# A change to a kernel

A Trainium2 kernel in Tile. Each change is traced through the code before it is run; then its result is given, and at the end why.

## The inputs

From the reference program:

~~~python
D_MODEL = 1024
BATCH = 1
SEQ = 256
DEPTH = 2
CTX_LEN = 256
GRID_W = 64
MLA_HEADS = 8
MLA_NOPE = 64
MLA_ROPE = 32
MLA_V = 64
MLA_QK = MLA_NOPE + MLA_ROPE
Q_LORA = 768
KV_LORA = 256
NA_HEADS = 8
NA_DIM = 64
NA_KH = 8
NA_KW = 16
D_FF = 4 * D_MODEL
N_BRANCH = 2
ROPE_BASE = 10000.0
ROPE_PAIRS = MLA_ROPE // 4
EPS = 1e-6
Q_BLOCK = 128
OFF_CQ = N_BRANCH * D_MODEL
OFF_CKV = OFF_CQ + Q_LORA
OFF_KR = OFF_CKV + KV_LORA
OFF_NA = OFF_KR + MLA_ROPE
IN_COLS = OFF_NA + 3 * NA_HEADS * NA_DIM
kernel_name = "hybrid_mla_natten_dit_trunk"
_drawn_inputs = setup_inputs
def setup_inputs(seed: int = 0) -> dict:
    key = jax.random.key(seed)
    ks = jax.random.split(key, 24)
    L = DEPTH
    gain = lambda k, n: 1.0 + _normal(k, (L, n), 0.1)
    return {
        "x": _normal(ks[0], (BATCH, SEQ, D_MODEL), 1.0),
        "c": _normal(ks[1], (BATCH, D_MODEL), 1.0),
        "ctx": _normal(ks[2], (BATCH, CTX_LEN, D_MODEL), 1.0),
        "c_ctx": _normal(ks[3], (D_MODEL,), 1.0),
        "w_ada": _normal(ks[4], (L, D_MODEL, 6 * D_MODEL), D_MODEL ** -0.5),
        "b_ada": _normal(ks[5], (L, 6 * D_MODEL), 0.02),
        "g_attn": gain(ks[6], D_MODEL),
        "w_in": _normal(ks[7], (L, D_MODEL, IN_COLS), D_MODEL ** -0.5),
        "g_qa": gain(ks[8], Q_LORA),
        "w_uq": _normal(ks[9], (L, Q_LORA, MLA_HEADS * MLA_QK), Q_LORA ** -0.5),
        "g_kva": gain(ks[10], KV_LORA),
        "w_ukv": _normal(ks[11], (L, KV_LORA, MLA_HEADS * (MLA_NOPE + MLA_V)), KV_LORA ** -0.5),
        "g_mla_q": gain(ks[12], MLA_QK),
        "g_mla_k": gain(ks[13], MLA_QK),
        "g_na_q": gain(ks[14], NA_DIM),
        "g_na_k": gain(ks[15], NA_DIM),
        "rpb": _normal(ks[16], (L, NA_HEADS, 2 * NA_KH - 1, 2 * NA_KW - 1), 0.1),
        "w_mla_o": _normal(ks[17], (L, MLA_HEADS * MLA_V, D_MODEL), (MLA_HEADS * MLA_V) ** -0.5),
        "w_na_o": _normal(ks[18], (L, NA_HEADS * NA_DIM, D_MODEL), (NA_HEADS * NA_DIM) ** -0.5),
        "w_out": _normal(ks[19], (L, D_MODEL, D_MODEL), D_MODEL ** -0.5),
        "g_mlp": gain(ks[20], D_MODEL),
        "w_ff1": _normal(ks[21], (L, D_MODEL, D_FF), D_MODEL ** -0.5),
        "w_ff2": _normal(ks[22], (L, D_FF, D_MODEL), D_FF ** -0.5),
    }
def setup_inputs(seed=0):
    import zlib
    import numpy as np
    out = dict(_drawn_inputs(seed))
    spreads = {}
    factors = {'g_attn': 3.37,
     'g_qa': 8.0,
     'g_kva': 3.461,
     'g_mla_q': 8.0,
     'g_mla_k': 8.0,
     'g_na_q': 8.0,
     'g_na_k': 8.0,
     'rpb': 8.0}
    for name, (base, spread) in spreads.items():
        noise = np.random.default_rng([zlib.crc32(name.encode()), seed]).standard_normal(out[name].shape)
        drawn = base * np.exp(spread * noise) if base else spread * noise
        out[name] = __import__('jax').numpy.asarray(drawn.astype(out[name].dtype))
    for name, factor in factors.items():
        out[name] = (out[name] * factor).astype(out[name].dtype)
    return out
~~~

## The kernel

This version passes the check below. Parts that the changes do not touch are left out, as marked.

~~~python
from contextlib import ExitStack, nullcontext
import concourse.bass as bass
import concourse.tile as tile
from concourse import mybir
from concourse._compat import with_exitstack
F32 = mybir.dt.float32
F32R = mybir.dt.float32r
AF = mybir.ActivationFunctionType
ALU = mybir.AluOpType
AX = mybir.AxisListType.X
D = 1024
KD = 8
DEPTH = 2
LC = 256
LX = 256
TT = LC + LX
GW = 64
ROWS = LX // GW
NH = 8
NOPE = 64
RD = 32
HD = 64
QK = NOPE + RD
QL = 768
KVL = 256
DFF = 4096
OFF_CQ = 2 * D
OFF_CKV = OFF_CQ + QL
OFF_KR = OFF_CKV + KVL
OFF_NA = OFF_KR + RD
RW = 31
RPB = 15 * RW
EPS = 1e-6
NRAW, NHL, NTMP = 5, 3, 5
NG0 = (6, 8)
CQ = ((0,1,2),(3,4,5),())
NSP = (4, 4, 4)
QSC = float(QK) ** -0.5
NSC = float(HD) ** -0.5
@with_exitstack
def trunk(ctx: ExitStack, tc, t):
    nc = tc.nc
    PSUM = bass.MemoryType.PSUM
    const = ctx.enter_context(tc.tile_pool(name="const", bufs=1))
    wp = ctx.enter_context(tc.tile_pool(name="w", bufs=1))
    act = ctx.enter_context(tc.tile_pool(name="act", bufs=1))
    sp = ctx.enter_context(tc.tile_pool(name="sp", bufs=1))
    pp = ctx.enter_context(tc.tile_pool(name="pp", bufs=1, space=PSUM))
    BANKS = {"A": 2, "B": 3, "C": 2, "D": 1}
    def ps(tag):
        return pp.tile([128, 512], F32, tag="ps" + tag, name="ps" + tag, bufs=BANKS[tag])
    cyc = [0]
    def psx():
        cyc[0] += 1
        return ps("ABCBABC"[cyc[0] % 7])
    ident = const.tile([128, 128], F32, name="ident")
    nc.sync.dma_start(out=ident, in_=t["ident"])
    rev = const.tile([128, 128], F32, name="rev")
    wmask = const.tile([128, GW], F32, name="wmask")
    ropec = const.tile([128, 2, 2, RD], F32, name="ropec")
    ropeq = const.tile([128, DEPTH, 2, 2, RD], F32, name="ropeq")
    gqr = const.tile([128, DEPTH, RD], F32, name="gqr")
    gkr = const.tile([128, DEPTH, RD], F32, name="gkr")
    gcm = const.tile([QK, DEPTH], F32, name="gcm")
    gcn = const.tile([128, DEPTH], F32, name="gcn")
    def bc(ap2d):
        return bass.AP(tensor=ap2d.tensor, offset=ap2d.offset, ap=[[0, 128]] + list(ap2d.ap))
    ones = const.tile([128, 4], F32, name="ones")
# ... lines 69 to 72 left out
    m32 = const.tile([128, 128], F32, name="m32")
    mhalf = const.tile([128, 1], F32, name="mhalf")
    nc.vector.memset(mhalf, -0.5)
    NPR = 48 + 8 + 8 + 6 + 2
    prow = [const.tile([NPR, 128], F32, name=f"prow{l}") for l in range(DEPTH)]
    crow = const.tile([16, 128], F32, name="crow")
    pT = const.tile([128, DEPTH, NPR], F32, name="pT")
    cT = const.tile([128, 16], F32, name="cT")
    xT_d = tc.dram_tile([128, KD, TT], F32, name="xT_d")
    g_d = tc.dram_tile([128, 16, TT], F32, name="g_d")
    def mm3(out, sh, sl, mh, ml, first, last):
        nc.tensor.matmul(out, sh, mh, start=first, stop=False)
        nc.tensor.matmul(out, sh, ml, start=False, stop=False)
        nc.tensor.matmul(out, sl, mh, start=False, stop=last)
    def raw_tile():
        return wp.tile([128, 1024], F32, tag="raw", name="raw", bufs=NRAW)
    def hl_tile():
        hi = wp.tile([128, 1024], F32R, tag="whi", name="whi", bufs=NHL)
        lo = wp.tile([128, 1024], F32R, tag="wlo", name="wlo", bufs=NHL)
        return hi, lo
    def v3(tl, k, n):
        return tl[:, : k * n].rearrange("p (k n) -> p k n", k=k)
    def wraw(w, k0, kc, c0, cols, alt=None):
        raw = v3(alt() if alt else raw_tile(), kc, cols)
        nc.sync.dma_start(
            out=raw,
            in_=w[k0 * 128:(k0 + kc) * 128, c0:c0 + cols].rearrange("(k p) f -> p k f", p=128),
        )
        return raw
    def wsplit(src, k, n):
        hi, lo = hl_tile()
        hi, lo = v3(hi, k, n), v3(lo, k, n)
        nc.scalar.activation(out=hi, in_=src, func=AF.Copy)
        nc.vector.tensor_tensor(out=lo, in0=src, in1=hi.bitcast(F32), op=ALU.subtract)
        return hi, lo
    def proj_a(w, k0, kc, f0, nf, moves, cols, evac, bank=None):
        mh, ml = moves
        N = cols.stop - cols.start
        per = 8 // kc
        for f in range(0, nf, per):
            raw = wraw(w, k0, kc, (f0 + f) * 128, per * 128)
            h, lo = wsplit(raw, kc, per * 128)
            for j in range(per):
                fs = slice(j * 128, (j + 1) * 128)
                o = (ps(bank[(f + j) % len(bank)]) if bank else psx())[:, :N]
                for k in range(kc):
                    mm3(o, h[:, k, fs], lo[:, k, fs], mh(k)[:, cols], ml(k)[:, cols], k == 0, k == kc - 1)
                evac(f + j, o)
                flush()
                step()
    def proj_tail(w, k0, fs, moves, halves, evac, hook):
        mh, ml = moves
        hl = [wsplit(wraw(w, k0, 8, f * 128, 128), 8, 128) for f in fs]
        for s_, c in halves:
            for i, (f, (h, lo)) in enumerate(zip(fs, hl)):
                o = psx()[:, :c.stop - c.start]
                for k in range(8):
                    hook(s_, i, k)
                    mm3(o, h[:, k], lo[:, k], mh(k)[:, c], ml(k)[:, c], k == 0, k == 7)
                evac(f, s_, c, o)
    side = []
    def step(n=1):
        while n and side:
            if next(side[0], side) is side:
                side.pop(0)
            else:
                n -= 1
    def rsqrt(dst, src):
        n = 1
        for d in src.shape[1:]:
            n *= d
        e = mhalf[:, 0:1].to_broadcast([128, n])
        return nc.gpsimd.tensor_tensor(out=dst, in0=src, in1=e, op=ALU.pow)
    silu = const.tile([128, KD, 32], F32, name="silu")
    modT = [const.tile([128, 48, 2], F32, name=f"modT{l}") for l in range(DEPTH)]
    A1 = [const.tile([128, KD, 2], F32, name=f"A1_{l}") for l in range(DEPTH)]
    A2 = [const.tile([128, KD, 2], F32, name=f"A2_{l}") for l in range(DEPTH)]
    G1 = [const.tile([128, KD, 2], F32, name=f"G1_{l}") for l in range(DEPTH)]
    def mod_use(l, j, f, n, m, zs=(0, 1)):
        if j in (1, 4):
            go = 48 if j == 1 else 56
            A = (A1 if j == 1 else A2)[l]
            nc.vector.scalar_tensor_tensor(
                out=A[:, f:f + n, zs[0]:zs[-1] + 1], in0=m, scalar=1.0,
                in1=pT[:, l, go + f:go + f + n].unsqueeze(2).to_broadcast([128, n, len(zs)]),
                op0=ALU.add, op1=ALU.mult)
        if j == 2:
            nc.vector.tensor_scalar(out=G1[l][:, f:f + n, zs[0]:zs[-1] + 1], in0=m, scalar1=0.5, scalar2=None, op0=ALU.mult)
    def ada_unit(l, j, f, bank="C", alt=None, defer=False, n=2):
        c0 = j * 8 + f
        o = ps(bank)
        for r in range(2):
            raw = wraw(t["w_ada"][l], r * 4, 4, c0 * 128, n * 128, alt)
# ... lines 166 to 172 left out
        s = sp.tile([128, 256], F32, tag="ada", name="ada", bufs=2)
        nc.scalar.activation(out=s[:, :n * 128], in_=o[:, :n * 128], func=AF.Copy)
        def second():
            o2 = ps(bank)
            for b in range(n):
                nc.tensor.transpose(o2[:, b * 128:(b + 1) * 128], s[:, b * 128:(b + 1) * 128], ident)
            m = modT[l][:, c0:c0 + n, :]
            nc.vector.tensor_reduce(
                out=m, in_=o2[:, :n * 128].rearrange("p (b g z) -> p b z g", b=n, g=4)[:, :, 0:2, :],
                op=ALU.add, axis=AX,
            )
            nc.vector.tensor_tensor(
                out=m, in0=m, in1=pT[:, l, c0:c0 + n].unsqueeze(2).to_broadcast([128, n, 2]), op=ALU.add)
            mod_use(l, j, f, n, m)
        if not defer:
            return second()
        ada_late.append(second)
    ada_late = []
    def ada_side(parts, acc):
        for l, j, zs in parts:
            accs = [acc(z) for z in zs]
            for k in range(KD):
                raw = wraw(t["w_ada"][l], k, 1, j * D, D)[:, 0]
                for z, tiles in zip(zs, accs):
                    sc = silu[:, k, z:z + 1]
                    c = 0
                    for a in tiles:
                        w = a.shape[-1]
                        if k == 0:
                            nc.vector.tensor_scalar(out=a, in0=raw[:, c:c + w], scalar1=sc, scalar2=None, op0=ALU.mult)
                        else:
                            nc.vector.scalar_tensor_tensor(out=a, in0=raw[:, c:c + w], scalar=sc, in1=a,
# ... lines 205 to 207 left out
            red = sp.tile([128, 64], F32, tag="red", name="red", bufs=2)
            for i, (z, tiles) in enumerate(zip(zs, accs)):
                c = 0
                for a in tiles:
                    for h in range(0, a.shape[-1], 512):
                        b = sp.tile([128, TT], F32, tag="tmp", name="ada", bufs=NTMP)
# ... lines 214 to 219 left out
            o = ps("C")
            nc.tensor.matmul(o[:, :32 * n], m32, red[:, :32 * n], start=True, stop=True)
            m = modT[l][:, j * 8:j * 8 + 8, zs[0]:zs[-1] + 1]
            for q in range(4):
                qs = slice(32 * q, 32 * q + 32)
                nc.vector.tensor_tensor(
                    out=m[qs], in0=o[qs, :32 * n].rearrange("p (z c q) -> p q c z", z=n, q=4)[:, q],
                    in1=pT[qs, l, j * 8:j * 8 + 8].unsqueeze(2).to_broadcast([32, 8, n]), op=ALU.add)
            mod_use(l, j, 0, 8, m, zs)
            yield
    def r_tok(acc, T, col):
        nt = T // 128
        o = ps("D")
        for i in range(nt):
            nc.tensor.matmul(o[:, i:i + 1], acc[:, i * 128:(i + 1) * 128], ones[:, col:col + 1],
                             start=True, stop=True)
        ms = sp.tile([128, 4], F32, tag="ms", name="ms", bufs=2)
        nc.vector.tensor_scalar(out=ms[:, :nt], in0=o[:, :nt], scalar1=EPS, scalar2=None, op0=ALU.add)
        r = sp.tile([128, 4], F32, tag="rt", name="rt", bufs=4)
        rsqrt(r[:, :nt], ms[:, :nt])
        return r
    def r_bcast(r, T, bank="D"):
        o = ps(bank)
        for i in range(T // 128):
            nc.tensor.matmul(o[:, i * 128:(i + 1) * 128], r[:, i:i + 1].to_broadcast([128, 128]), ident,
                             start=True, stop=True)
        return o
    def sumsq_k(acc, k, xT, cols):
        if k == 0:
            nc.scalar.activation(out=acc[:, cols], in_=xT[:, k, cols], func=AF.Square)
            return
        sq = sp.tile([128, TT], F32, tag="tmp", name="sq", bufs=NTMP)
        nc.scalar.activation(out=sq[:, cols], in_=xT[:, k, cols], func=AF.Square)
        nc.vector.tensor_tensor(out=acc[:, cols], in0=acc[:, cols], in1=sq[:, cols], op=ALU.add)
    def rms_a(acc, cols, bank, pin=False):
        n = (cols.stop - cols.start) // 128
        o = ps(bank)
        for i in range(n):
            mm = nc.tensor.matmul(o[:, 256 + i:257 + i], acc[:, cols.start + i * 128:cols.start + (i + 1) * 128],
                                  ones[:, 0:1], start=True, stop=True)
            if pin:
                tc.keep_in_program_order(mm)
        ms = sp.tile([128, 4], F32, tag="ms", name="ms", bufs=2)
        nc.vector.tensor_scalar(out=ms[:, :n], in0=o[:, 256:256 + n], scalar1=EPS, scalar2=None, op0=ALU.add)
        r = sp.tile([128, 4], F32, tag="rt", name="rt", bufs=4)
        rsqrt(r[:, :n], ms[:, :n])
        return o, r, n
    def rms_b(o, r, n, pin=False):
        for i in range(n):
            mm = nc.tensor.matmul(o[:, i * 128:(i + 1) * 128], r[:, i:i + 1].to_broadcast([128, 128]), ident,
                                  start=True, stop=True)
            if pin:
                tc.keep_in_program_order(mm)
        return o
    def norm_apply(k, xT, R, A, SH, hh, hl, streams, half=False):
        u = sp.tile([128, TT], F32, tag="tmp", name="u", bufs=NTMP)
        for s, c in streams:
            nc.vector.scalar_tensor_tensor(out=u[:, c], in0=xT[:, k, c], scalar=A[:, k, s:s + 1],
                                           in1=R[:, :c.stop - c.start] if half else R[:, c],
                                           op0=ALU.mult, op1=ALU.mult)
        for s, c in streams:
            nc.scalar.activation(out=hh[:, k, c], in_=u[:, c], func=AF.Identity, bias=SH[:, k, s:s + 1])
        for s, c in streams:
            nc.vector.scalar_tensor_tensor(out=hl[:, k, c], in0=u[:, c], scalar=SH[:, k, s:s + 1],
                                           in1=hh[:, k, c].bitcast(F32), op0=ALU.add, op1=ALU.subtract)
    def atile(tag, T=TT, dt=F32R, n=8):
        a = act.tile([128, 4096], dt, tag=tag, name=tag, bufs=2 if tag in "hG" else 1)
        return a[:, :n * T].rearrange("p (k n) -> p k n", k=n)
    def load_rows(l, eng):
        o = 0
        for src, n in ((t["b_ada"][l], 48), (t["g_attn"][l], 8), (t["g_mlp"][l], 8), (t["g_qa"][l], 6),
                       (t["g_kva"][l], 2)):
            eng.dma_start(out=prow[l][o:o + n, :], in_=src.rearrange("(r q) -> r q", q=128))
            o += n
    def rows_t(l):
        o = ps("D")
        nc.tensor.transpose(o[:, :NPR], prow[l], ident[:NPR, :NPR])
        nc.vector.tensor_copy(pT[:, l, :], o[:, :NPR])
    warm = const.tile([128, 1], F32, name="warm")
# ... lines 299 to 302 left out
    xpool = pre_ctx.enter_context(tc.tile_pool(name="pre", bufs=1))
    xT = xpool.tile([128, KD, TT], F32, name="xT")
    gcm2 = const.tile([NOPE, DEPTH], F32, name="gcm2")
    gcn2 = const.tile([128, DEPTH], F32, name="gcn2")
    xrow = act.tile([128, 4096], F32, tag="G", name="xrow", bufs=2).rearrange("p (i d) -> p i d", i=4)
# ... lines 308 to 311 left out
    o = ps("D")
# ... lines 313 to 315 left out
    e = const.tile([128, 16], F32, name="e")
    nc.scalar.activation(out=e, in_=cT, func=AF.Exp, scale=-1.0)
    nc.vector.tensor_scalar(out=e, in0=e, scalar1=1.0, scalar2=None, op0=ALU.add)
    nc.vector.reciprocal(out=e, in_=e)
# ... lines 320 to 323 left out
    def block_sum():
        id4 = ident.rearrange("p (q i) -> p i q", q=4)
        nc.vector.tensor_reduce(out=m32[:, 0:32], in_=id4, op=ALU.add, axis=AX)
        nc.vector.tensor_copy(m32[:, 32:128].rearrange("p (q i) -> p q i", q=3),
                              m32[:, 0:32].unsqueeze(1).to_broadcast([128, 3, 32]))
# ... lines 329 to 341 left out
    def late_gains():
        keep, v = tc.keep_in_program_order, nc.vector
        keep(v.memset(gcm[NOPE:QK, :], 1.0))
        keep(v.tensor_scalar(out=gqr, in0=gqr, scalar1=QSC, scalar2=None, op0=ALU.mult))
        keep(v.scalar_tensor_tensor(out=gcm[0:NOPE], in0=gcm[0:NOPE], scalar=QSC, in1=gcm2, op0=ALU.mult, op1=ALU.mult))
        keep(v.scalar_tensor_tensor(out=gcn, in0=gcn, scalar=NSC, in1=gcn2, op0=ALU.mult, op1=ALU.mult))
        for l in range(DEPTH):
            keep(v.tensor_tensor(out=ropeq[:, l].rearrange("p a b d -> p (a b) d"),
                                 in0=ropec.rearrange("p a b d -> p (a b) d"),
                                 in1=gqr[:, l, :].unsqueeze(1).to_broadcast([128, 4, RD]), op=ALU.mult))
    def load_xT(k):
        o = ps("AABBBABB"[k])
        for i in range(4):
            nc.tensor.transpose(o[:, i * 128:(i + 1) * 128], xrow[:, i, k * 128:(k + 1) * 128], ident)
        if k % 2:
            nc.vector.tensor_copy(xT[:, k, :], o)
        else:
            nc.scalar.activation(out=xT[:, k, :], in_=o, func=AF.Copy)
    for k in range(KD):
        load_xT(k)
    ss0 = const.tile([128, 4], F32, name="ss0")
    for i in range(4):
        junk = xpool.tile([128, D], F32, tag="junk", name="junk", bufs=1)
        nc.scalar.activation(out=junk, in_=xrow[:, i], func=AF.Square, accum_out=ss0[:, i:i + 1])
    nc.vector.tensor_scalar(out=ss0, in0=ss0, scalar1=1.0 / D, scalar2=EPS, op0=ALU.mult, op1=ALU.add)
    r0 = sp.tile([128, 4], F32, tag="rt", name="rt", bufs=4)
    rsqrt(r0, ss0)
    R0p = r_bcast(r0, TT, "A")
    R0 = sp.tile([128, TT], F32, tag="acc", name="R0", bufs=2)
    nc.vector.tensor_copy(R0, R0p)
    spare = act.tile([128, 6144], F32, tag="M", name="spare", bufs=1).rearrange("p (i n) -> p i n", i=6)
    nalt = [0]
    def alt():
        nalt[0] += 1
        return spare[:, nalt[0] % 6]
    both = [(0, slice(0, LC)), (1, slice(LC, TT))]
    nxt = []
    def flush():
        while ada_late:
            ada_late.pop(0)()
    for l in range(DEPTH):
        last = l == DEPTH - 1
# ... lines 384 to 386 left out
        TQ = c_q.stop - c_q.start
# ... lines 388 to 390 left out
        SH1, SH2, GT2 = modT[l][:, 0:8, :], modT[l][:, 24:32, :], modT[l][:, 40:48, :]
        hh, hl = nxt[:2] if l else (atile("h"), atile("h"))
        groups = ((0, 1), (1, 1), (2, 2), (4, 2), (6, 2))
        def ada2(gi):
            if gi < len(groups):
                k, n = groups[gi]
                ada_unit(0, 1, k, "C", alt, True, n)
                ada_unit(0, 0, k, "D", alt, True, n)
                flush()
# ... lines 400 to 418 left out
        nc.sync.dma_start(out=xT_d, in_=xT)
        def ckv_pair(pair, outs, hook=None):
            n = 0
            for wh, wl, ks in ckv_w:
                for j, k in enumerate(ks):
                    if hook:
                        hook(k)
                    for o, tk in zip(outs, pair):
                        cs = slice(tk * 128, (tk + 1) * 128)
                        mm3(o[:, :KVL + RD], hh[:, k, cs], hl[:, k, cs], wh[:, j], wl[:, j], k == 0, k == KD - 1)
        def ckv_load(i):
            kc = (3, 3, 2)[i]
            h, lo = wsplit(wraw(w_in, 3 * i, kc, OFF_CKV, KVL + RD), kc, KVL + RD)
            return h, lo, list(range(3 * i, 3 * i + kc))
        def ckv_hook(k):
            if k == 4:
                nxt.append(rms_a(nxt[2], both[1][1], "C", True))
            if k == 7:
                nxt[3](1, rms_b(*nxt[4], True))
# ... lines 438 to 443 left out
        ap = ap_ctx.enter_context(tc.tile_pool(name=f"attn{l}", bufs=1))
        ch, cl = atile("G"), atile("G")
        def lat_evac(f, g, src, cols, acc, first):
            n = cols.stop - cols.start
            sq = acc if first else sp.tile([128, TT], F32, tag="tmp", name="sq", bufs=NTMP)
            nc.scalar.activation(out=sq[:, :n], in_=src, func=AF.Square)
            if not first:
                nc.vector.tensor_tensor(out=acc[:, :n], in0=acc[:, :n], in1=sq[:, :n], op=ALU.add)
            nc.scalar.activation(out=ch[:, f, cols], in_=src, func=AF.Copy, scale=g)
            nc.vector.scalar_tensor_tensor(out=cl[:, f, cols], in0=src, scalar=g,
                                           in1=ch[:, f, cols].bitcast(F32), op0=ALU.mult, op1=ALU.subtract)
        mqk = act.tile([128, 6144], F32, tag="M", name="mqk", bufs=1)
        mqk = mqk.rearrange("p (t h d) -> p t h d", t=8, h=NH)
        mq, mk = mqk[:, 0:4], mqk[:, 4:8]
        mv = ap.tile([128, 4, NH, HD], F32, tag="v", name="mv", bufs=1)
        kr = ap.tile([128, 4, RD], F32, tag="kr", name="kr", bufs=1)
        krs = ap.tile([128, 4], F32, tag="krs", name="krs", bufs=1)
        turn = [0]
        def proj_b(load, nk, act_h, act_l, toks, N, evac, banks=None):
            tiles = [load(i) for i in range(nk)]
            total = sum(len(x[2]) for x in tiles)
# ... lines 465 to 483 left out
        H = lambda k: hh[:, k]
        Lo = lambda k: hl[:, k]
        def loader(w, k0, c0, W, kper, kc):
            def f(i):
                raw = wraw(w, k0 + i * kper, kper, c0, W)
                h, lo = wsplit(raw, kper, W)
                return h, lo, list(range(i * kper, (i + 1) * kper))
            return f
        def small(tag, n=8, bufs=4):
            return sp.tile([128, n], F32, tag=tag, name=tag, bufs=bufs)
        def sqt():
            return sp.tile([128, TT], F32, tag="tmp", name="sq", bufs=NTMP)
        def head_ss(dst, src, n, dim, scale=1.0):
            sq = sqt()[:, :n * dim].rearrange("p (h d) -> p h d", h=n)
            nc.scalar.activation(out=sq, in_=src, func=AF.Square, scale=scale)
            nc.vector.tensor_reduce(out=dst, in_=sq, op=ALU.add, axis=AX)
        def fin_r(dst, ss, dim):
            nc.gpsimd.tensor_scalar(out=ss, in0=ss, scalar1=1.0 / dim, scalar2=EPS, op0=ALU.mult, op1=ALU.add)
            rsqrt(dst, ss)
        def hstat(name):
            return ap.tile([128, 4, NH], F32, name=name)
        def rope(z, tab, lt, n):
            a = sp.tile([128, 256], F32, tag="ro", name="ro", bufs=2)[:, :n * RD].rearrange("p (h d) -> p h d", h=n)
            b = sp.tile([128, 256], F32, tag="ro", name="ro", bufs=2)[:, :n * RD].rearrange("p (h d) -> p h d", h=n)
            cs = tab[:, lt, 0, :].unsqueeze(1).to_broadcast([128, n, RD])
            sn = tab[:, lt, 1, :].unsqueeze(1).to_broadcast([128, n, RD])
            nc.gpsimd.tensor_tensor(out=a, in0=z, in1=cs, op=ALU.mult)
            nc.gpsimd.tensor_tensor(out=b, in0=z, in1=sn, op=ALU.mult)
            zz, aa, bb = (x.rearrange("p h (a b d) -> p h a b d", a=2, b=2) for x in (z, a, b))
            for i in range(2):
                nc.gpsimd.tensor_tensor(out=zz[:, :, :, i], in0=aa[:, :, :, i], in1=bb[:, :, :, 1 - i], op=ALU.add)
        kvss = ap.tile([128, 4], F32, name="kvss")
        ckt = {}
        def ckv_evac(tk, o):
            z = sp.tile([128, TT], F32, tag="tmp", name="ckt", bufs=NTMP)
# ... lines 519 to 538 left out
        accq = sp.tile([128, TT], F32, tag="acc", name="accq", bufs=2)
# ... lines 540 to 556 left out
        rk = ap.tile([128, 4], F32, name="rk")
        fin_r(rk, kvss, KVL)
        def gate_evac(f, o):
            g = sp.tile([128, TT], F32, tag="tmp", name="g", bufs=NTMP)
            nc.scalar.activation(out=g[:, :TQ], in_=o, func=AF.Tanh, scale=0.5)
            nc.scalar.dma_start(out=g_d[:, f, :TQ], in_=g[:, :TQ])
        ngate = [0]
        def gates(n, bank="A"):
            for _ in range(n):
                f = ngate[0]
                proj_a(w_in, 0, KD, f, 1, (H, Lo), c_q, lambda _, o: gate_evac(f, o), bank)
                ngate[0] += 1
        if l == 0:
            block_sum()
            side.append(ada_side(((0, 2, (0, 1)),), lambda z: [ap.tile([128, TT], F32, tag="P", name="ada", bufs=4)
# ... lines 572 to 576 left out
        def q_stat(tk):
            fin_r(qrs[:, tk, :], qrs[:, tk, :], QK)
            nc.gpsimd.tensor_scalar(out=qrs[:, tk, :], in0=qrs[:, tk, :], scalar1=rq[:, tk - q0:tk - q0 + 1],
                                    scalar2=0.0, op0=ALU.mult, op1=ALU.add)
        def q_fin(tk):
            z = mq[:, tk, :, NOPE:QK]
            if tk >= 2:
                rope(z, ropeq[:, l], tk - 2, NH)
            else:
                nc.gpsimd.tensor_tensor(out=z, in0=z, in1=gqr[:, l, :].unsqueeze(1).to_broadcast([128, NH, RD]),
                                        op=ALU.mult)
        def k_stat(tk):
            ss = krr[:, tk, :]
            nc.gpsimd.tensor_scalar(out=ss, in0=ss, scalar1=krs[:, tk:tk + 1], scalar2=0.0, op0=ALU.add, op1=ALU.add)
            fin_r(krr[:, tk, :], ss, QK)
            nc.gpsimd.tensor_scalar(out=krz[:, tk, :], in0=krr[:, tk, :], scalar1=rk[:, tk:tk + 1], scalar2=0.0,
                                    op0=ALU.mult, op1=ALU.add)
        for h0, n in ((0, 3), (3, 3), (6, 2)):
            def evac(tk, o):
                dst = mq[:, tk, h0:h0 + n, :]
                nc.scalar.activation(out=dst, in_=o.rearrange("p (h d) -> p h d", h=n), func=AF.Copy)
                head_ss(qrs[:, tk, h0:h0 + n], dst, n, QK, rq[:, tk - q0:tk - q0 + 1])
                if h0 == 6:
                    q_stat(tk)
                if tk % 2:
                    step()
            proj_b(loader(t["w_uq"][l], 0, h0 * QK, n * QK, 3, 2), 2, lambda k: ch[:, k], lambda k: cl[:, k],
                   list(range(q0, 4)), n * QK, evac)
        for hf in range(2):
            def evac(tk, o):
                hs = slice(hf * 4, (hf + 1) * 4)
                src = o.rearrange("p (h d) -> p h d", h=4)
                rs = rk[:, tk:tk + 1]
                dst = mk[:, tk, hs, 0:NOPE]
                nc.vector.tensor_copy(dst, src[:, :, 0:NOPE])
                nc.scalar.activation(out=mv[:, tk, hs, :], in_=src[:, :, NOPE:128], func=AF.Copy, scale=rs)
                head_ss(krr[:, tk, hs], dst, 4, NOPE, rs)
                if hf == 1:
                    k_stat(tk)
                if tk % 2:
                    step()
            proj_b(loader(t["w_ukv"][l], 0, hf * 512, 512, 2, 1), 1, lambda k: ch[:, 6 + k], lambda k: cl[:, 6 + k],
                   [0, 1, 2, 3], 512, evac)
        def k_fin(tk):
            z = mk[:, tk, :, 0:NOPE]
            nc.gpsimd.tensor_tensor(out=z, in0=z, in1=krz[:, tk, :].unsqueeze(2).to_broadcast([128, NH, NOPE]),
                                    op=ALU.mult)
            nc.gpsimd.tensor_tensor(out=mk[:, tk, :, NOPE:QK], in0=kr[:, tk, :].unsqueeze(1).to_broadcast([128, NH, RD]),
                                    in1=krr[:, tk, :].unsqueeze(2).to_broadcast([128, NH, RD]), op=ALU.mult)
# ... lines 626 to 631 left out
        def qk_tile(n=TT):
            tag = "qk" if n == TT else "qq"
            return ap.tile([128, n], F32R, tag=tag, name="qk", bufs=8 if not last else 4)
        def split_ps(hi, lo, src, g=None):
            if g is None:
                nc.scalar.activation(out=hi, in_=src, func=AF.Copy)
                nc.vector.tensor_tensor(out=lo, in0=src, in1=hi.bitcast(F32), op=ALU.subtract)
            else:
                nc.scalar.activation(out=hi, in_=src, func=AF.Copy, scale=g)
                nc.vector.scalar_tensor_tensor(out=lo, in0=src, scalar=g, in1=hi.bitcast(F32),
                                               op0=ALU.mult, op1=ALU.subtract)
        def prep_mla(h):
            o = ps("C")
            for tk in range(q0, 4):
                nc.tensor.transpose(o[:QK, tk * 128:(tk + 1) * 128], mq[:, tk, h, :], ident)
            qh, ql = qk_tile(TQ), qk_tile(TQ)
            split_ps(qh[:QK], ql[:QK], o[:QK, c_q], gcm[:, l:l + 1])
            o = ps("C")
            for tk in range(4):
                nc.tensor.transpose(o[:QK, tk * 128:(tk + 1) * 128], mk[:, tk, h, :], ident)
            kh, kl = qk_tile(), qk_tile()
            split_ps(kh[:QK, :], kl[:QK, :], o[:QK, :])
            return qh, ql, kh, kl, h
        def score_mla(o, p, tk, K):
            qh, ql, kh, kl, _ = p
            cs = slice((tk - q0) * 128, (tk - q0 + 1) * 128)
            mm3(o, qh[:QK, cs], ql[:QK, cs], kh[:QK, :K], kl[:QK, :K], True, True)
        def prep_na(hp):
# ... lines 660 to 671 left out
            for h in (2 * hp, 2 * hp + 1):
                bias = ap.tile([128, 2, ROWS, GW], F32, tag="bias", name="bias", bufs=3 + l)
# ... lines 674 to 683 left out
        def softmax(tiles, K):
# ... lines 685 to 692 left out
            for (o, b), nm in zip(tiles, nms):
                pt = ap.tile([128, TT], F32, tag="P", name="P", bufs=4)
# ... lines 695 to 703 left out
        def soft(p, toks, K):
            P = []
            for tk in toks:
                o = ps("B")[:, :K]
                score_mla(o, p, tk, K)
                nm = small("nm", 1)
                nc.vector.tensor_reduce(out=nm, in_=o, op=ALU.max, axis=AX, negate=True)
                pt = ap.tile([128, TT], F32, tag="P", name="P", bufs=4)
                s = small("sm", 1)
# ... lines 713 to 715 left out
                nm = nm2
                nc.scalar.activation(out=pt[:, :K], in_=o, func=AF.Exp, bias=nm, scale=sc, accum_out=s)
                ri = small("ri", 1)
                nc.vector.reciprocal(out=ri, in_=s)
                nc.vector.tensor_scalar(out=pt[:, :K], in0=pt[:, :K], scalar1=ri, scalar2=None, op0=ALU.mult)
                P.append(pt)
            return flip(P, K, ident)
        def flip(P, K, perm):
            out = []
            for kp in range(K // 256):
# ... lines 726 to 730 left out
                pT_ = ap.tile([128, 2, 256], F32, tag="PT", name="PT", bufs=4)
                if kp == 0:
                    nc.scalar.activation(out=pT_, in_=o.rearrange("p (a n) -> p a n", a=2), func=AF.Copy)
                else:
                    nc.vector.tensor_copy(pT_, o.rearrange("p (a n) -> p a n", a=2))
                out.append(pT_)
            return out
        groups = ([] if last else [([0, 1], LC, 0)]) + [([2, 3], TT, 1)]
        def mix(yo, st, K, vsel, hp, ta, tb):
            oc = slice(st * 256, (st + 1) * 256)
            nkt = K // 128
            for kt in reversed(range(nkt)):
                for z, tr in ((1, tb), (0, ta)):
                    lead = z == 1 and kt == nkt - 1
                    with nullcontext() if lead else tc.high_priority(2000):
                        mm = nc.tensor.matmul(
                            yo[z * 64:(z + 1) * 64, oc], vsel(kt, 2 * hp + z), tr[kt // 2][:, kt % 2, :],
                            start=kt == nkt - 1, stop=kt == 0, tile_position=(0, z * 64))
                    if not lead:
                        tc.keep_in_program_order(mm)
        def attend_mla(vsel, ev):
            nxt = prep_mla(0)
            for hp in range(NH // 2):
                pa = nxt
                pb = prep_mla(2 * hp + 1)
                yo = ps("D")
                for gi, (toks, K, st) in enumerate(groups):
                    ta = soft(pa, toks, K)
                    if gi == len(groups) - 1 and hp < NH // 2 - 1:
                        nxt = prep_mla(2 * hp + 2)
                    tb = soft(pb, toks, K)
                    mix(yo, st, K, vsel, hp, ta, tb)
                ev(hp, yo[:, c_q])
        def attend_na(vsel, ev):
            nxt = prep_na(0)
            for hp in range(NH // 2):
                qh, ql, kh, kl, biases = nxt
                yo = ps("D")
                def scores(os, tk, K, head):
                    cs = slice((tk - q0) * 128, (tk - q0 + 1) * 128)
                    for n, (q_, k_) in enumerate(((qh, kl), (ql, kh), (qh, kh))):
                        for z in (1, 0):
                            zs = slice(z * HD, (z + 1) * HD)
                            lead = head and n == 0 and z
                            with nullcontext() if lead else tc.high_priority(2000):
                                mm = nc.tensor.matmul(os[z], q_[zs, cs], k_[zs, :K], start=n == 0, stop=n == 2)
                            if not lead:
                                tc.keep_in_program_order(mm)
                for gi, (toks, K, st) in enumerate(groups):
                    P = [[], []]
                    if K == LC:
# ... lines 782 to 784 left out
                        for i, tk in enumerate(toks):
                            for z, pt in enumerate(softmax([(b[:, i * LC:(i + 1) * LC], None) for b in banks], K)):
                                P[z].append(pt)
                    else:
                        for tk in toks:
                            banks = [ps("B"), ps("B")]
                            scores(banks, tk, K, True)
                            bs = [b[:, tk - 2].rearrange("p i j -> p (i j)") for b in biases]
                            for z, pt in enumerate(softmax(list(zip(banks, bs)), K)):
                                P[z].append(pt)
                    if gi == len(groups) - 1 and hp < NH // 2 - 1:
                        nxt = prep_na(hp + 1)
                    ta, tb = (flip(p, K, rev) for p in P)
                    mix(yo, st, K, vsel, hp, ta, tb)
                ev(hp, yo[:, c_q])
        yv = act.tile([128, 4096], F32, tag="G", name="yv", bufs=2)
        y1 = yv[:, :2048].rearrange("p (k n) -> p k n", k=4)
        nv = yv[:, 2048:].rearrange("p (t n) -> p t n", t=4)
        def ev_y1(hp, o):
            nc.scalar.activation(out=y1[:, hp, c_q], in_=o, func=AF.Copy)
        attend_mla(lambda kt, h: mv[:, kt, h, :], ev_y1)
        nqk = act.tile([128, 4096], F32, tag="G", name="nqk", bufs=2).rearrange("p (t n) -> p t n", t=8)
        nrs = ap.tile([128, 8, NH], F32, name="nrs")
        def chunk_na(part, half, toks):
            def evac(tk, o):
                cs = slice(half * 256, (half + 1) * 256)
                if part == 2:
                    nc.scalar.activation(out=nv[:, tk, cs], in_=o, func=AF.Copy)
                    return
                i = 4 * part + tk
                nc.scalar.activation(out=nqk[:, i, cs], in_=o, func=AF.Copy)
                head_ss(nrs[:, i, half * 4:half * 4 + 4], nqk[:, i, cs].rearrange("p (h d) -> p h d", h=4), 4, HD)
                if half == 1:
                    fin_r(nrs[:, i, :], nrs[:, i, :], HD)
                    z = nqk[:, i, :].rearrange("p (h d) -> p h d", h=NH)
                    nc.gpsimd.tensor_tensor(out=z, in0=z, in1=nrs[:, i, :].unsqueeze(2).to_broadcast([128, NH, HD]),
                                            op=ALU.mult)
            proj_b(loader(w_in, 0, OFF_NA + part * 512 + half * 256, 256, 4, 8), 2, H, Lo, toks, 256, evac, "one")
            if (part, half) in ((0, 1), (2, 0), (2, 1)):
                step(2)
        if l == 0:
            av = []
            def acc_v(z):
                if z == 0:
                    av[:] = [ap.tile([128, 2, D], F32, tag="v", name="ada", bufs=1)]
                return [av[0][:, z]]
            side.append(ada_side(((0, 4, (0, 1)), (0, 3, (0, 1))), acc_v))
        for part in (1, 0, 2):
            for half in range(2):
                chunk_na(part, half, list(range(q0, 4)) if part == 0 else [0, 1, 2, 3])
        ym = act.tile([128, 6144], F32R, tag="M", name="ym", bufs=1).rearrange("p (z k n) -> p z k n", z=3, k=4)
        nc.scalar.activation(out=ym[:, 2, :, c_q], in_=y1[:, :, c_q], func=AF.Copy)
        def ev_y2(hp, o):
            nc.scalar.activation(out=ym[:, 0, hp, c_q], in_=o, func=AF.Copy)
            nc.vector.tensor_tensor(out=ym[:, 1, hp, c_q], in0=o, in1=ym[:, 0, hp, c_q].bitcast(F32), op=ALU.subtract)
        attend_na(lambda kt, h: nv[:, kt, h * HD:(h + 1) * HD], ev_y2)
        gates(16 - ngate[0])
        step(99)
        ap_ctx.close()
        po_ctx = ExitStack()
        po = po_ctx.enter_context(tc.tile_pool(name=f"post{l}", bufs=1))
        xT = po.tile([128, KD, TQ], F32, name="xT")
        gh, gl = atile("h", TQ), atile("h", TQ)
        y1l = po.tile([128, 8 * TQ], F32R, tag="fl", name="y1l", bufs=1)[:, :2048].rearrange("p (k n) -> p k n", k=4)
        for k in range(4):
            nc.vector.tensor_tensor(out=y1l[:, k, c_q], in0=y1[:, k, c_q], in1=ym[:, 2, k, c_q].bitcast(F32),
                                    op=ALU.subtract)
        wa, wb = t["w_mla_o"][l], t["w_na_o"][l]
        ys = ((lambda k: ym[:, 2, k, c_q], lambda k: y1l[:, k, c_q]), (lambda k: ym[:, 0, k, c_q], lambda k: ym[:, 1, k, c_q]))
        def acc_g(z):
            return [po.tile([128, 2, D], F32, tag="gx", name="ada", bufs=2)[:, 0]]
        def gate_load(f):
            g = po.tile([128, 2, 2, TQ], F32, tag="gx", name="g2", bufs=2 if l == 0 else 3)
            for b in range(2):
                nc.scalar.dma_start(out=g[:, b], in_=g_d[:, 8 * b + f:8 * b + f + 2, :TQ])
            return g
        g2s = [gate_load(0), gate_load(2)]
        for f in range(0, 8, 2):
            if f == 4:
                nc.scalar.dma_start(out=xT, in_=xT_d[:, :, c_q])
            g2f = g2s[f // 2]
            wab = [wsplit(wraw(w_, 0, 4, f * 128, 256), 4, 256) for w_ in (wa, wb)]
            for j in range(2):
                zs = [None, None]
                fs = slice(j * 128, (j + 1) * 128)
                g2 = g2f[:, :, j]
                for b in (0, 1):
                    (h, lo), (yh, yl) = wab[b], ys[b]
                    o = psx()[:, :TQ]
                    for k in range(4):
                        mm3(o, h[:, k, fs], lo[:, k, fs], yh(k), yl(k), k == 0, k == 3)
# ... lines 876 to 879 left out
                eng = nc.vector if f + j >= 6 else nc.gpsimd
                m = sp.tile([128, TT], F32, tag="tmp", name="m", bufs=NTMP)
                eng.tensor_tensor(out=m[:, :TQ], in0=g2[:, 0], in1=g2[:, 1], op=ALU.add)
                nc.scalar.activation(out=gh[:, f + j, :], in_=m[:, :TQ], func=AF.Copy)
                eng.tensor_tensor(out=gl[:, f + j, :], in0=m[:, :TQ], in1=gh[:, f + j, :].bitcast(F32),
                                  op=ALU.subtract)
                step()
            if f < 4:
                g2s.append(gate_load(f + 4))
        streams = [(1, slice(0, LX))] if last else both
        loc = slice(0, TQ)
        def res_one(gate, f, s_, c, o):
            nc.vector.scalar_tensor_tensor(out=xT[:, f, c], in0=o, scalar=gate[:, f, s_:s_ + 1],
                                           in1=xT[:, f, c], op0=ALU.mult, op1=ALU.add)
        def res_add(gate, then=None):
            def f_(f, o):
                for s_, c in streams:
                    res_one(gate, f, s_, c, o[:, c])
                if then:
                    then(f, loc)
            return f_
        def last_product(w, k0, moves, gate, acc, then):
            sq = lambda f, c: sumsq_k(acc, f, xT, c)
            def ev(f, s_, c, o):
                res_one(gate, f, s_, c, o)
                sq(f, c)
            if last:
                proj_a(w, k0, KD, 0, 8, moves, loc, res_add(gate, sq))
                return [rms_b(*rms_a(acc, loc, "D"))]
            Rs = []
            def hook(s_, i, k):
                if (s_, i, k) == (1, 1, 0):
                    Rs.append(rms_a(acc, both[0][1], "D", True))
                if (s_, i, k) == (1, 1, 5):
                    then(rms_b(*Rs[0], True))
            proj_a(w, k0, KD, 0, 6, moves, loc, res_add(gate, sq))
            proj_tail(w, k0, (6, 7), moves, both, ev, hook)
            return acc
        if l == 0:
            rows_t(1)
        mh, ml = atile("G", TQ), atile("G", TQ)
        def norm_2(i, R):
            for k in range(KD):
                norm_apply(k, xT, R, A2[l], SH2, mh, ml, [streams[i]], True)
        acc2 = sp.tile([128, TT], F32, tag="acc", name="acc", bufs=2)
        Rs = last_product(t["w_out"][l], 0, (lambda k: gh[:, k], lambda k: gl[:, k]), G1[l], acc2,
                          lambda R: norm_2(0, R))
        if last:
            norm_2(0, Rs[0])
        R2 = []
        def ff1_hook(f):
            if f == 1:
                R2.append(rms_a(Rs, both[1][1], "C", True))
            if f == 2:
                norm_2(1, rms_b(*R2[0], True))
        def ff1(g):
            if g % 2 == 0:
                ah, al = atile("h", TQ), atile("h", TQ)
            else:
                ah = act.tile([128, 4096], F32R, tag="M", name="fa", bufs=1)[:, :8 * TQ].rearrange("p (k n) -> p k n", k=8)
                al = po.tile([128, 8 * TQ], F32R, tag="fl", name="fl", bufs=1).rearrange("p (k n) -> p k n", k=8)
            def ev(f, o):
                r = sp.tile([128, TT], F32, tag="tmp", name="r", bufs=NTMP)
                nc.scalar.activation(out=r[:, :TQ], in_=o, func=AF.Relu)
                s = sp.tile([128, TT], F32, tag="tmp", name="s", bufs=NTMP)
                nc.vector.tensor_tensor(out=s[:, :TQ], in0=r[:, :TQ], in1=r[:, :TQ], op=ALU.mult)
                nc.scalar.activation(out=ah[:, f, :], in_=s[:, :TQ], func=AF.Copy)
                nc.gpsimd.tensor_tensor(out=al[:, f, :], in0=s[:, :TQ], in1=ah[:, f, :].bitcast(F32), op=ALU.subtract)
            n0 = 0
            if g == 0 and not last:
                n0 = 3
                hls = [wsplit(wraw(t["w_ff1"][l], 0, KD, f * 128, 128), KD, 128) for f in range(n0)]
                os = [psx() for _ in range(n0)]
                for s_, c in both:
                    for f, (o, (h, lo)) in enumerate(zip(os, hls)):
                        if s_ == 0:
                            ff1_hook(f)
                        for k in range(KD):
                            mm3(o[:, c], h[:, k], lo[:, k], mh[:, k, c], ml[:, k, c], k == 0, k == KD - 1)
                for f, o in enumerate(os):
                    ev(f, o)
                    step()
            proj_a(t["w_ff1"][l], 0, KD, g * 8 + n0, 8 - n0, (lambda k: mh[:, k], lambda k: ml[:, k]), loc,
                   lambda f, o: ev(f + n0, o),
                   "BCCD" if last else None)
            return ah, al
        def ff2(g, a):
            if g == 3:
                acc = sp.tile([128, TT], F32, tag="acc", name="acc", bufs=2)
                nh = [atile("h"), atile("h")]
                def norm_1(i, R):
                    for k in range(KD):
                        norm_apply(k, xT, R, A1[1], modT[1][:, 0:8], *nh, [both[i]], True)
                acc = last_product(t["w_ff2"][l], g * 8, (lambda k: a[0][:, k], lambda k: a[1][:, k]), GT2, acc,
                                   lambda R: norm_1(0, R))
                nxt.extend((*nh, acc, norm_1))
                return
            proj_a(t["w_ff2"][l], g * 8, 8, 0, 8, (lambda k: a[0][:, k], lambda k: a[1][:, k]), loc, res_add(GT2))
            step(4)
        if last:
            yo = [[ps(b) for b in "AB"] for _ in range(2)]
            xtok = po.tile([128, 2, D], F32, name="xtok")
            g2row = po.tile([128, D], F32, name="g2row")
        def to_tokens():
            for f in range(0, KD, 2):
                o = ps("C")
                for j in range(2):
                    for i in range(2):
                        nc.tensor.transpose(o[:, i * 256 + j * 128:i * 256 + (j + 1) * 128],
                                            xT[:, f + j, i * 128:(i + 1) * 128], ident)
                nc.scalar.activation(out=xtok[:, :, f * 128:(f + 2) * 128],
                                     in_=o.rearrange("p (i n) -> p i n", i=2), func=AF.Copy)
            for h in range(2):
                o = ps("C")
                for f in range(4):
                    nc.tensor.matmul(o[:, f * 128:(f + 1) * 128], GT2[:, h * 4 + f, 1:2].to_broadcast([128, 128]), ident,
                                     start=True, stop=True)
                nc.vector.tensor_copy(g2row[:, h * 512:(h + 1) * 512], o)
        def ff2_tok(g, a):
            for k in range(8):
                raw = wraw(t["w_ff2"][l], g * 8 + k, 1, 0, D)
                wh, wl = wsplit(raw, 1, D)
                first, end = g == 0 and k == 0, g == 3 and k == 7
                for i in range(2):
                    ts = slice(i * 128, (i + 1) * 128)
                    for j in range(2):
                        js = slice(j * 512, (j + 1) * 512)
                        mm3(yo[i][j], a[0][:, k, ts], a[1][:, k, ts], wh[:, 0, js], wl[:, 0, js], first, end)
                        if end:
                            xo = po.tile([128, 512], F32, tag="xo", name="xo", bufs=4)
# ... lines 1010 to 1012 left out
        if l == 0:
            side.append(ada_side(((0, 5, (0, 1)), (1, 1, (0, 1)), (1, 0, (0, 1)), (1, 2, (1,)), (1, 4, (1,)),
                                  (1, 3, (1,)), (1, 5, (1,))), acc_g))
        second = ff2_tok if last else ff2
        prev = ff1(0)
        if last:
            to_tokens()
        for g in range(1, 4):
# ... lines 1021 to 1028 left out
_INS = ["x", "c", "ctx", "c_ctx", "w_ada", "b_ada", "g_attn", "w_in", "g_qa", "w_uq", "g_kva", "w_ukv",
        "g_mla_q", "g_mla_k", "g_na_q", "g_na_k", "rpb", "w_mla_o", "w_na_o", "w_out", "g_mlp", "w_ff1", "w_ff2"]
def _consts():
    import numpy as np
    pairs = RD // 4
    inv = (np.float32(10000.0) ** (-np.arange(pairs, dtype=np.float32) / np.float32(pairs))).astype(np.float32)
    tok = np.arange(LX)
    ar = (tok // GW).astype(np.float32)[:, None] * inv
    ac = (tok % GW).astype(np.float32)[:, None] * inv
    cr, sr, cc, sc = (f(a).astype(np.float32) for a in (ar, ac) for f in (np.cos, np.sin))
    C = np.concatenate([cr, cr, cc, cc], 1)
    S = np.concatenate([sr, -sr, sc, -sc], 1)
    rope = np.stack([C, S], 1).reshape(2, 128, 2, RD).transpose(1, 0, 2, 3)
    col = np.arange(GW)
    st = np.clip(col - 8, 0, GW - 16)
    ok = (col[None, :] >= st[:, None]) & (col[None, :] < st[:, None] + 16)
    m = np.where(ok, np.float32(0), np.float32(-1e30)).astype(np.float32)[::-1]
    z = np.zeros((GW, GW), np.float32)
# ... lines 1047 to 1053 left out
def kernel(**inputs):
# ... lines 1055 to 1063 left out
    for name, a in src.items():
        arrays[f"in_{name}_dram"] = a
        t[name] = nc.dram_tensor(f"in_{name}_dram", a.shape, _mybir.dt.from_np(a.dtype), kind="ExternalInput").ap()
    t["out"] = nc.dram_tensor("out_0_dram", (1, LX, D), F32, kind="ExternalOutput").ap()
# ... lines 1068 to 1072 left out
~~~

## The check

Each version is built for the chip and then run in the instruction-level simulator with its race detector on. The run must end, and the outputs must be finite and agree with the reference within bounds. A version can fail by a data race, a semaphore race, a deadlock, NaN or inf, wrong values, a read of memory that it has not written, or a refusal by the build. The simulator fills memory that was never written with NaN and refuses most reads of bytes that still belong to an earlier tile. Tile gives a tile its slot at its first write; tiles of one tag take their slots in the order in which the code first writes them, while other ready work may be reordered; a deadlock over slots is found when the kernel is built. The race detector takes semaphore waits and drains, with what follows from them, as order. Queue order serves between TensorE's matmuls and transposes, except in the row-tile case below; on another engine it does not order a compute instruction's write after an earlier compute instruction's read, whatever the distance. It also counts as data races, when nothing orders them, two engines on one PSUM bank and 32-partition quadrant, reads included; two matmuls from different row tiles of one tiling mode into one bank and quadrant; and two Pool instructions in which different Q7 cores both read or both write the same 16 partitions, the cores being counted from each operand's start partition. A wait on an engine's compute instruction covers its earlier compute instructions. Most reads of SBUF or PSUM bytes last written under another tensor's name are refused, padding included.

## Change 1, to the kernel above

~~~diff
--- before.py
+++ after.py
@@ -105,7 +105,7 @@
         nc.scalar.activation(out=hi, in_=src, func=AF.Copy)
         nc.vector.tensor_tensor(out=lo, in0=src, in1=hi.bitcast(F32), op=ALU.subtract)
         return hi, lo
-    def proj_a(w, k0, kc, f0, nf, moves, cols, evac, bank=None):
+    def proj_a(w, k0, kc, f0, nf, moves, cols, evac, bank=None, hook=None):
         mh, ml = moves
         N = cols.stop - cols.start
         per = 8 // kc
@@ -116,6 +116,8 @@
                 fs = slice(j * 128, (j + 1) * 128)
                 o = (ps(bank[(f + j) % len(bank)]) if bank else psx())[:, :N]
                 for k in range(kc):
+                    if hook:
+                        hook(f + j, k)
                     mm3(o, h[:, k, fs], lo[:, k, fs], mh(k)[:, cols], ml(k)[:, cols], k == 0, k == kc - 1)
                 evac(f + j, o)
                 flush()
@@ -904,8 +906,8 @@
                 res_one(gate, f, s_, c, o)
                 sq(f, c)
             if last:
-                proj_a(w, k0, KD, 0, 8, moves, loc, res_add(gate, sq))
-                return [rms_b(*rms_a(acc, loc, "D"))]
+                proj_a(w, k0, KD, 0, 8, moves, loc, res_add(gate, lambda f, c: (then(f), sq(f, c))))
+                return acc
             Rs = []
             def hook(s_, i, k):
                 if (s_, i, k) == (1, 1, 0):
@@ -917,21 +919,37 @@
             return acc
         if l == 0:
             rows_t(1)
-        mh, ml = atile("G", TQ), atile("G", TQ)
+        NM = TQ + 2 * l
+        mh, ml = atile("G", NM), atile("G", NM)
+        R2s = sp.tile([128, TQ], F32, tag="acc", name="R2s", bufs=2) if last else None
+        if last:
+            shift = SH2[:, :, 1:2].to_broadcast([128, KD, 2])
+            nc.scalar.activation(out=mh[:, :, TQ:NM], in_=shift, func=AF.Copy)
+            nc.vector.tensor_tensor(out=ml[:, :, TQ:NM], in0=shift, in1=mh[:, :, TQ:NM].bitcast(F32), op=ALU.subtract)
+        def gained(k):
+            g = A2[l][:, k, 1:2]
+            nc.scalar.activation(out=mh[:, k, loc], in_=xT[:, k], func=AF.Copy, scale=g)
+            nc.vector.scalar_tensor_tensor(out=ml[:, k, loc], in0=xT[:, k], scalar=g, in1=mh[:, k, loc].bitcast(F32),
+                                           op0=ALU.mult, op1=ALU.subtract)
         def norm_2(i, R):
             for k in range(KD):
                 norm_apply(k, xT, R, A2[l], SH2, mh, ml, [streams[i]], True)
         acc2 = sp.tile([128, TT], F32, tag="acc", name="acc", bufs=2)
         Rs = last_product(t["w_out"][l], 0, (lambda k: gh[:, k], lambda k: gl[:, k]), G1[l], acc2,
-                          lambda R: norm_2(0, R))
-        if last:
-            norm_2(0, Rs[0])
+                          gained if last else lambda R: norm_2(0, R))
         R2 = []
         def ff1_hook(f):
             if f == 1:
                 R2.append(rms_a(Rs, both[1][1], "C", True))
             if f == 2:
                 norm_2(1, rms_b(*R2[0], True))
+        def rms_hook(f, k):
+            if (f, k) == (1, 0):
+                R2.append(rms_a(Rs, loc, "D", True))
+            if (f, k) == (1, 5):
+                nc.vector.tensor_copy(R2s, rms_b(*R2[0], True)[:, :TQ])
+                wait.pop(0)()
+        wait = []
         def ff1(g):
             if g % 2 == 0:
                 ah, al = atile("h", TQ), atile("h", TQ)
@@ -940,7 +958,13 @@
                 al = po.tile([128, 8 * TQ], F32R, tag="fl", name="fl", bufs=1).rearrange("p (k n) -> p k n", k=8)
             def ev(f, o):
                 r = sp.tile([128, TT], F32, tag="tmp", name="r", bufs=NTMP)
-                nc.scalar.activation(out=r[:, :TQ], in_=o, func=AF.Relu)
+                if last:
+                    b = sp.tile([128, 1], F32, tag="sh", name="sh", bufs=4)
+                    nc.vector.tensor_copy(b, o[:, TQ:TQ + 1])
+                    nc.vector.tensor_tensor(out=r[:, :TQ], in0=o[:, loc], in1=R2s, op=ALU.mult)
+                    nc.scalar.activation(out=r[:, :TQ], in_=r[:, :TQ], func=AF.Relu, bias=b)
+                else:
+                    nc.scalar.activation(out=r[:, :TQ], in_=o, func=AF.Relu)
                 s = sp.tile([128, TT], F32, tag="tmp", name="s", bufs=NTMP)
                 nc.vector.tensor_tensor(out=s[:, :TQ], in0=r[:, :TQ], in1=r[:, :TQ], op=ALU.mult)
                 nc.scalar.activation(out=ah[:, f, :], in_=s[:, :TQ], func=AF.Copy)
@@ -959,9 +983,9 @@
                 for f, o in enumerate(os):
                     ev(f, o)
                     step()
-            proj_a(t["w_ff1"][l], 0, KD, g * 8 + n0, 8 - n0, (lambda k: mh[:, k], lambda k: ml[:, k]), loc,
-                   lambda f, o: ev(f + n0, o),
-                   "BCCD" if last else None)
+            proj_a(t["w_ff1"][l], 0, KD, g * 8 + n0, 8 - n0, (lambda k: mh[:, k], lambda k: ml[:, k]), slice(0, NM),
+                   lambda f, o: wait.append(lambda: ev(0, o)) if last and g == f == 0 else ev(f + n0, o),
+                   "BCCD" if last else None, rms_hook if last and g == 0 else None)
             return ah, al
         def ff2(g, a):
             if g == 3:
~~~

### Trace

1. The hunks, in order.
- `proj_a` gains `hook=None` and calls `hook(f + j, k)` before each `mm3`.
- In `last_product`, the `last` branch calls `then(f)` before `sq(f, c)`. It returns `acc` in place of a bank D tile.
- `NM = TQ + 2 * l` widens `mh`, `ml` (act tag G, 2 slots). `R2s` is added (sp tag acc, 2 slots), along with two writes of columns TQ:NM. `gained(k)` writes `mh[:, k, loc]` and `ml[:, k, loc]`.
- The final-layer call of `norm_2` goes.
- `rms_hook` and the list `wait` are added, using bank D at f = 1.
- `ev` in the last layer copies a column into `b` (new tag sh, 4 slots), multiplies by `R2s`, then applies Relu with a bias.
- The ff1 `proj_a` runs over `slice(0, NM)` and defers the first evacuation of g = 0.

2. Shapes. At l = 0, TQ is 512 and NM is 512, so nothing widens and `cols` equals the old `loc`. At l = 1, TQ is 256 and NM is 258. `atile("G", 258)` uses 8·258 = 2064 of 4096 elements. Row k = 7 spans 1806..2063, inside the tile. The matmul output is `ps(...)[:, :258]`, 1032 bytes of a 2048-byte bank, and the moving operand is 258 columns, under 512. Row starts are multiples of 1032 bytes, aligned for a 4-byte type. The shapes close.

3. Algebra. The old operand was x·A·R + SH, with R one value per token. The new product over columns 0..255 is Wᵀ(x·A), and column 256 is Wᵀ·SH. `in0=o[:, loc], in1=R2s, op=ALU.mult` gives R·Wᵀ(xA). `func=AF.Relu, bias=b` then adds the per-feature shift before Relu. The output partition is the feature and the column is the token, so a [128,1] bias and a [128,256] R have the right orientations. The values match up to rounding.

4. Is every part of x final when `gained(f)` reads it? `res_add` runs `res_one(gate, f, 1, slice(0,256), o)` and then `then(f, loc)`, whose lambda calls `gained(f)` followed by `sumsq_k`. For f = 0 the Square writes `acc[:, 0:256]`; for f = 4 and f = 7 a tmp tile is added to it. `xT[:, f]` is not changed after f in this layer's product, and `to_tokens` only reads it. Closed.

5. Who writes the shift and gain? `SH2` is `modT[1][:, 24:32, :]`, and only z = 1 is asked for by parts `(1, 3, (1,))` and `(1, 4, (1,))`. The new code reads `SH2[:, :, 1:2]` and `A2[l][:, k, 1:2]`, both z = 1. Could the earlier read of `SH2` come before the side job is traced? That list is appended at l = 0. Layer 1 runs `step(99)` before its `ap_ctx.close()`, ahead of this point. Some lines of `ada_side` are left out, but the list has seven parts, so even a yield per k and per z plus the shown one gives at most 73. The values exist by then.

6. Coverage of `mh`, `ml`. Columns 256..257 of all eight k are written by ScalarE and VectorE from the [128,8,2] broadcast, and columns 0..255 by `gained` for k = 0..7. The ff1 matmul reads 0..257, all under the names mh and ml. Column 257 of the product is never read. The writes are fp32r by Copy and subtract, the same split form as `norm_apply`.

7. G slots. The l = 1 order is ch, cl, yv, nqk, mh, ml. The first writes of mh and ml now come before `last_product` instead of after it. Are yv and nqk finished? `y1` is last read by the `y1l` loop, `nv` and `nqk` by `attend_na`, and all of these are earlier in the code. `gh`, `gl` use tag h. No held tile blocks the move.

8. acc slots. `R2s` is declared before `acc2`, but its first write is in `rms_hook`. The write order is accq, acc2, R2s. The norm accumulator carried from layer 0 ends at `rms_a(nxt[2], ...)`, and accq ends with the query statistics (left out in part, but inside the attention phase). acc2 and R2s then take the two slots, with no later request in layer 1. No slot cycle.

9. Bank walk for ff1(0), last layer, "BCCD". f = 0 writes a B tile and its evacuation is stored in `wait`. For f = 1 a C tile is opened. At k = 0 `rms_a(Rs, loc, "D", True)` writes columns 256 and 257 of D, reading `acc[:, 0:256]`. At k = 5 `rms_b` writes D columns 0..255, VectorE copies them to `R2s`, and `wait.pop(0)()` runs `ev(0, o)`. f = 2 uses C, f = 3 uses D after the copy released it, f = 4 uses B, and f = 7 uses D again. The four `yo` tiles are named after `last_product` but first written in `ff2_tok`, after ff1(0); with them B still has its third slot and C both.

10. Does inserting `start=True` matmuls in the open C group damage it? The Trainium skill's PSUM page limits the clearing to the bank holding the output, across the quadrants written. D is another bank. Inside D, `rms_b` clears bits but not data, each of its matmuls is a single-shot group, and `ms` has already consumed columns 256..257 because r depends on it.

11. Can the pinned matmuls deadlock? `rms_b` waits for Pool's pow, which waits for VectorE's `ms`, which waits for `rms_a`. That needs acc2, complete after w_out f = 7. VectorE has nothing traced before `ms` that needs the k = 5 matmul. `ev(0)` follows `rms_b` in code, and its multiply reads only B and R2s. Weight slots: f = 1 has its raw and hi/lo tiles before the hook, and f = 0's pair needs no evacuation to be released. Closed.

12. Deferred closure. `wait.append(...) if last and g == f == 0 else ev(f + n0, o)` stores once, since n0 is 0 and the hook is given only at g = 0. The pop happens once, at (1, 5). `o` is the argument of that call, so it is not rebound. `wait` is defined before ff1 is called.

13. Operands in `ev`. VectorE copies PSUM column 256 to SBUF, and its multiply has one PSUM input and one SBUF input, within the PSUM page's limit of one PSUM tensor input. ScalarE reads and writes `r` in place with an SBUF bias. `b` rotates over four slots and r, s over five tmp slots, each consumed shortly after. Pool still touches only SBUF.

14. Space. act is 90112 bytes and the weights 45056. The printed sp tags come to about 19.3 KiB and const about 8.3 KiB. Each layer's post pool is 49152: 3 × 16384 at l = 0; 8192 + 8192 + 12288 + 8192 + 4096 + 8192 at l = 1. The sum is about 212600 against about 212,800 usable, so it is close. Taking 32-byte slots, tag sh adds 4 × 32 = 128 bytes, and R2s reuses an existing slot. The small tags of `softmax` and some const lines are left out, so the total cannot be settled exactly. The printed lines leave room for 128 bytes, narrowly.

15. Weighing. The riskiest new access is the delayed read of f = 0's B bank and of `R2s` in the middle of f = 1. It closes on `nc.vector.tensor_copy(R2s, ...)` being traced just before `wait.pop(0)()`, with B having a free third slot. No data fault was found, and the only residual is the tight SBUF sum. The forecast is that the version passes.

Verdict before the run: it passes the check (chance of passing: 84 in 100).

### Result

The version passed the check. It also gave the right result on a Trainium2 chip.

## Why change 1 passed

A near version read memory that it had not written, or went out of bounds:

~~~text
RuntimeError: Attempt to read data for sbuf tensor R2s_11193 (id: 1710) accessed memory that's potentially conflicting with
  - accq_8041 (line 541, id: 1236)
~~~

From that version to this one:

~~~diff
--- before.py
+++ after.py
@@ -949,4 +949,6 @@
             if (f, k) == (1, 5):
                 nc.vector.tensor_copy(R2s, rms_b(*R2[0], True)[:, :TQ])
+                wait.pop(0)()
+        wait = []
         def ff1(g):
             if g % 2 == 0:
@@ -983,5 +985,5 @@
                     step()
             proj_a(t["w_ff1"][l], 0, KD, g * 8 + n0, 8 - n0, (lambda k: mh[:, k], lambda k: ml[:, k]), slice(0, NM),
-                   lambda f, o: ev(f + n0, o),
+                   lambda f, o: wait.append(lambda: ev(0, o)) if last and g == f == 0 else ev(f + n0, o),
                    "BCCD" if last else None, rms_hook if last and g == 0 else None)
             return ah, al
~~~

The weakest place is the f = 0 evacuation of `ff1(0)`. In the last layer `ev` reads `R2s` in `in0=o[:, loc], in1=R2s, op=ALU.mult`, but `R2s` is first written in `rms_hook` at `(f, k) == (1, 5)`, after the f = 0 product. Code order must therefore delay that evacuation. `wait.append(lambda: ev(0, o)) if last and g == f == 0` stores it. `wait.pop(0)()`, on the line after `nc.vector.tensor_copy(R2s, ...)`, runs it, so the multiply is traced as a read after the write. From f = 1 on, `evac` follows the hook anyway.

The near version had `lambda f, o: ev(f + n0, o)` and no pop, so `ev(0)` was traced before any write of `R2s`. Its message names a read of `R2s` in bytes that conflict with `accq`. Both names share `tag="acc"` with `bufs=2`. In layer 1 the first writes run accq, acc2, R2s, so the third takes accq's slot. That the reader was the f = 0 multiply is likely, since the message does not name the instruction. The deciding rule, that most reads of bytes last written under another tensor's name are refused, comes from the check and the message.

The held B tile does no harm: f = 1 and f = 2 use C, f = 3 uses D, and f = 4 takes another of three B slots.

The trace in hindsight. The forecast was right. Steps 8, 9 and 12 decided it: first-write order accq, acc2, R2s, one append, one pop after the copy. Recounts agree, but for the yields: row 7 at 1806..2063 of 4096, 258 columns or 1032 bytes in a 2048-byte bank, act 90112, weights 45056, both post pools 49152, seven parts giving 73 yields, below 99. Step 5 supposed a yield per k and per z in left-out lines of `ada_side`. Step 7 relied on the partly hidden `prep_na` and `attend_na`, and step 14 on hidden softmax tiles. The pass settles those doubts for the build and simulator: the space fits and the z = 1 values exist. The chip run gave the right result.

To carry over. When a scale is moved from a product's operand to its evacuation and computed inside a later product of the same loop, check that every evacuation reading the scale, the first included, is traced after the scale's first write. Check also that the PSUM tile held meanwhile leaves a free slot for the products in between.
